# A change to a kernel

A Trainium2 kernel in raw Bass. Each change is traced through the code before it is run; then its result is given, and at the end why.

## The inputs

From the reference program:

~~~python
D_MODEL = 1024
BATCH = 1
SEQ = 512
DEPTH = 1
HEAD_DIM = 64
ROPE_DIM = HEAD_DIM // 4
ROPE_THETA = 500000.0
DIFF_HEADS = 4
DIFF_V_DIM = 2 * HEAD_DIM
NSA_HEADS = 8
NSA_KV_HEADS = 2
NSA_GROUP = NSA_HEADS // NSA_KV_HEADS
N_BRANCH = 3
CMP_BLOCK = 32
CMP_STRIDE = 16
CMP_HIDDEN = 4 * HEAD_DIM
SEL_BLOCK = 64
SEL_TOP_N = 16
WINDOW = 512
D_FF = 2816
Q_BLOCK = 128
SEL_Q_CHUNK = 64
MIX_WIDTH = DIFF_HEADS * DIFF_V_DIM + NSA_HEADS * HEAD_DIM
IN_SIZES = (DIFF_HEADS * 2 * HEAD_DIM, DIFF_HEADS * 2 * HEAD_DIM, DIFF_HEADS * DIFF_V_DIM,
            NSA_HEADS * HEAD_DIM) + (NSA_KV_HEADS * HEAD_DIM,) * 6 + (NSA_HEADS * N_BRANCH,)
IN_WIDTH = sum(IN_SIZES)
EPS = 1e-6
NEG_INF = -1e30
FORCE_SCORE = 1e9
DEPTH_2 = 2
N_MEM = 256
MIX_WIDTH_2 = D_MODEL
MEM_HEADS = 4
MEM_WIDTH = MEM_HEADS * HEAD_DIM
MAIN_WIDTH = MIX_WIDTH_2 - MEM_WIDTH
SB_HEADS = MAIN_WIDTH // HEAD_DIM
CONV_WIDTH = 3
D_FF_2 = -(-8 * D_MODEL // (3 * 256)) * 256
N_A_LAYERS = DEPTH_2 // 2
def setup_inputs(seed=0):
    out = dict(first_inputs(seed))
    for name, value in second_inputs(seed + 1).items():
        if name != "x":
            out[name + "_2"] = value
    return out
def setup_inputs(seed=0):
    import zlib
    import numpy as np
    out = dict(_drawn_inputs(seed))
    spreads = {}
    factors = {'lambda_k1': 8.0,
     'lambda_q2': 8.0,
     'cmp_pe_k': 8.0,
     'mix_norm_2': 3.147,
     'kv_norm_2': 37.273,
     'ffn_norm_2': 4.401,
     'mem_norm_2': 8.0,
     'final_norm_2': 8.23}
    for name, (base, spread) in spreads.items():
        noise = np.random.default_rng([zlib.crc32(name.encode()), seed]).standard_normal(out[name].shape)
        drawn = base * np.exp(spread * noise) if base else spread * noise
        out[name] = jnp.asarray(drawn.astype(out[name].dtype))
    for name, factor in factors.items():
        out[name] = (out[name] * factor).astype(out[name].dtype)
    return out
~~~

## The kernel

This version passes the check below. Parts that the changes do not touch are left out, as marked.

~~~python
from contextlib import ExitStack
import numpy as np
import concourse.bass as bass
from concourse import mybir
P = 128
S = 512
NT = S // P
D = 1024
KC = D // P
FF = 2816
FC = FF // P
M = 256
DH = 64
# ... lines 14 to 16 left out
NCMP = 31
NG = 2
LAMBDA_INIT = 0.2
QSCALE = DH ** -0.5
RING = 4
LOADS = RING // 2
PARTS = [("mem", 8), ("gu0", 2 * FC), ("down0", FC),
# ... lines 24 to 33 left out
GAINS = ["mem", "ff1_pre", "ff1_post", "mix_pre", "mix_post", "ff2_pre", "ff2_post",
         "mixA", "ffnA", "kv", "mixB", "ffnB", "final"]
GCOL = {g: KC * i for i, g in enumerate(GAINS)}
C_SUB = KC * len(GAINS)
C_LAM = C_SUB + 1
C_PE = C_LAM + 4
C_W2 = C_PE + 32
C_CONV = C_W2 + 256
NSMALL = C_CONV + 18
K_ONE, K_NEG, K_TRI, K_ID, K_PERM, K_MASK, K_COS, K_SIN, K_ROW = 0, 128, 256, 384, 512, 640, 768, 1280, 1792
NCONST = K_ROW + 32
B_ID, B_CAUSAL, B_STRICT, B_CMP = 0, 128, 256, 384
NCONSTB = B_CMP + NT * 32
NORMS = [("mem", KC), ("ff1_pre", KC), ("ff1_post", KC), ("mix_pre", KC),
         ("sub0", 1), ("sub1", 1), ("sub2", 1), ("sub3", 1), ("mix_post", KC), ("ff2_pre", KC),
         ("ff2_post", KC), ("mixA", KC), ("ffnA", KC), ("kv", KC), ("ffnB", KC), ("final", KC)]
NIDX, SQ0, ADD0 = {}, {}, {}
_q = _a = 0
for _i, (_name, _n) in enumerate(NORMS):
    NIDX[_name], SQ0[_name], ADD0[_name] = _i, _q, _a
    _q += _n
    _a += _n - 1
PROJ = {
    "mem": [(k, 2 * l + j) for l in range(2) for k in ("mk", "mv") for j in range(2)],
    "proj1": ([("kc", 0), ("vc", 0)] + [("dv", j) for j in range(4)] + [("vs", 0), ("vw", 0), ("gl", 0)]
              + [x for j in range(4) for x in (("dk", j), ("w1k", j))] + [("ks", 0), ("kw", 0), ("dq", 0), ("dq", 1), ("w1v", 0), ("dq", 2), ("w1v", 1), ("dq", 3), ("w1v", 2),
                 ("nq", 0), ("w1v", 3), ("nq", 1), ("nq", 2), ("nq", 3)]),
    "projA": [x for c in range(6) for x in (("cg", c), ("cu", c), ("cb", c))] + [("qa", 0), ("qa", 1)],
    "kv": [("sk", j) for j in range(6)] + [("sv", j) for j in range(6)],
    "projB": [("qb", j) for j in range(8)],
}
TURNED = ("mv", "dv", "vs", "vw", "gl", "sv")
ROTARY = ("dk", "ks", "kw", "dq", "nq")
JOBS = {}
_t = _f = _tf = _rf = 0
for _part, _units in PROJ.items():
    JOBS[_part] = []
    _n = 0
    for _u, (_kind, _j) in enumerate(_units):
        _x = dict(kind=_kind, j=_j, u=U0[_part] + _u)
        if not _kind.startswith("w1"):
            _x.update(n=_n, t=_t)
            _n += 1
            _t += 1
        if _kind in TURNED:
            _tf += 1
            _x.update(f=_f, c=_tf)
            _f += 1
        elif _kind in ROTARY:
            _rf += 1
            _x.update(f=_f, c=_rf)
            _f += 1
        JOBS[_part].append(_x)
TAKEN = {p: max(x["t"] for x in v if "t" in x) + 1 for p, v in JOBS.items()}
FLIPS = {x["f"]: x for v in JOBS.values() for x in v if "f" in x}
XN = {n: i for i, n in enumerate(
    ["mem", "ff1", "proj1", "out1", "ff2", "projA", "outA", "ffnA", "kv", "projB", "outB", "ffnB"])}
XU = {n: i for i, n in enumerate(["ff1", "mix1", "ff2", "mixA", "ffnA", "mixB", "ffnB"])}
def attention_quads(part):
    out = []
    if part == "mix1":
        for c in range(4):
# ... lines 96 to 113 stand in the diff
    return [(x, b) for i, x in enumerate(qs) for b in range(x["blocks"])
            if 4 * (i + 1) + 4 * (b + 1) // x["blocks"] - 1 + SHIFT == 4 * t + m]
def number_quads():
    plans, s, q, e, o = {}, 0, 0, 0, 0
    for part in ("mix1", "mixA", "mixB"):
        plans[part] = attention_quads(part)
# ... lines 120 to 126 stand in the diff
            e += x["blocks"]
            o += x["end"]
    return plans, s
TILE_ORDER = (3, 0, 2, 1)
ATT, NSTEP = number_quads()
QUADS = [x for part in ("mix1", "mixA", "mixB") for x in ATT[part]]
SUB_AT = 6
TILE_END = {t: n for n, t in enumerate(t for t, x in enumerate(ATT["mix1"]) if x["end"] and t >= 4)}
SHIFT = 1
LAG_P = 1
LAG_C = 2
HID_TURN = [("kw", 0), ("nq", 2)]
POOL_X_AT = 2
EARLY = 6
SIDE = {"mem": 1, "ff1": 1, "proj1": 2, "ff2": 2, "projA": 2, "ffnA": 2, "kv": 2, "ffnB": 2}
SSQ_AT = {"mem": 2, "ff1": 2, "proj1": 3, "ff2": 3, "projA": 3, "ffnA": 3, "kv": 3, "ffnB": 3}
LAG_T = 4
LAG_V = 6
SBANKS = 6
def program(nc, xT, memT, wstream, small, consts, constsb, out):
    F, R, BF = mybir.dt.float32, mybir.dt.float32r, mybir.dt.bfloat16
    ALU, ACT, AX = mybir.AluOpType, mybir.ActivationFunctionType, mybir.AxisListType
    ctx = ExitStack()
    with ctx:
        def sb(name, shape, dt=F):
            return ctx.enter_context(nc.sbuf_tensor(name, shape, dt))
        def sem(name):
            return ctx.enter_context(nc.semaphore(name))
        X = sb("X", [P, KC, S])
        XH = sb("XH", [P, KC, S], R)
        XL = sb("XL", [P, KC, S], R)
        W = sb("WORK", [P, FC, S])
        RAW = sb("RAW", [P, RING, D])
        WH = sb("WH", [P, RING, KC, P], R)
        WL = sb("WL", [P, RING, KC, P], R)
        HH = sb("HH", [P, 2, S], R)
        HL = sb("HL", [P, 2, S], R)
        RSTD = sb("RSTD", [P, S])
        LNV = sb("LNV", [P, S])
        SQ = sb("SQ", [P, 2, S])
        TMP = sb("TMP", [P, 2, S])
        Y0 = sb("Y0", [P, S])
        SUMS = sb("SUMS", [P, 2, P], R)
        ACC = sb("ACC", [P, S])
        PB = sb("PB", [P, 4, S])
        PT = sb("PT", [P, 2, S])
        CST = sb("CST", [P, NCONST])
        CSB = sb("CSB", [P, NCONSTB], BF)
        SM = sb("SM", [P, NSMALL])
        MK = sb("MK", [P, 2, 2, M])
        MV = sb("MV", [P, 2, 2, M])
        NMAX = sb("NMAX", [P, NSTEP])
        RSUM = sb("RSUM", [P, NSTEP])
        REC = sb("REC", [P, NSTEP])
        GATE = sb("GATE", [P, NT, 24])
        LAM = sb("LAM", [P, 8])
        HID = sb("HID", [P, 2, 2, 2 * NCMP])
        KCT = sb("KCT", [P, 32])
        VC = sb("VC", [32, P])
        EPSB = sb("EPSB", [P, 1])
        PS = ctx.enter_context(nc.psum_tensor("PS", [P, 8, S], F))
        Q = W
        V_DIFF = W[:, 14:18, :]
        V_SEL = W[:, 18, :].rearrange("p (t c) -> p t c", t=NT)
        V_WIN = W[:, 19, :].rearrange("p (t c) -> p t c", t=NT)
        V_SB = W[:, 14:20, :].rearrange("p a b -> p (a b)").rearrange("p (t c) -> p t c", t=NT)
        ASLOT = [PB[:, 2, :], PB[:, 3, :], W[:, 20, :], W[:, 21, :]]
        ESLOT = [PT[:, 0, :], PT[:, 1, :], TMP[:, 0, :], TMP[:, 1, :]]
        PSLOT = [PB[:, m, :] for m in range(4)] + [W[:, 20, :], W[:, 21, :], Y0[:, :], ACC[:, :]]
        Z = W[:, 16:20, :].rearrange("p a b -> p (a b)").rearrange("p (t c) -> p t c", t=2)[:, :, 0:S + 2]
        BH = HH[:, :, :].rearrange("p a b -> p (a b)")[:, 0:16 * 2 * NCMP].rearrange("p (l n) -> p l n", l=16)
        BL = HL[:, :, :].rearrange("p a b -> p (a b)")[:, 0:16 * 2 * NCMP].rearrange("p (l n) -> p l n", l=16)
        BT = PT[:, :, :].rearrange("p a b -> p (a b)")[:, 0:16 * 2 * NCMP]
        ONES, NEGS, TRI = CST[:, K_ONE:K_ONE + P], CST[:, K_NEG:K_NEG + P], CST[:, K_TRI:K_TRI + P]
        IDF, PERM = CST[:, K_ID:K_ID + P], CST[:, K_PERM:K_PERM + P]
        COS, SIN = CST[:, K_COS:K_COS + S], CST[:, K_SIN:K_SIN + S]
        CSB_IN = W[:, 8:10, :].rearrange("p a b -> p (a b)")[:, 0:NCONSTB]
        IDB = CSB[:, B_ID:B_ID + P]
        def split_x(stage, k, cols=S):
            if stage == "mem":
                c, r = 4 + k // 2, slice((k % 2) * M, (k % 2 + 1) * M)
# ... lines 208 to 221 left out
        sq_ready = sem("sq_ready")
        sq_added = sem("sq_added")
        ssq_done = sem("ssq_done")
# ... lines 225 to 243 left out
        qk_done = sem("qk_done")
        nmax_ready = sem("nmax_ready")
        exp_done = sem("exp_done")
# ... lines 247 to 249 left out
        pv_done = sem("pv_done")
        o_taken = sem("o_taken")
# ... lines 252 to 267 left out
        SBSTEPS = [(2 * c + r, j) for c in range(6) for j in range(NT - 1, -1, -1) for r in range(2)]
        def y_wait(eng, part, k):
            if part.startswith("out"):
                eng.wait_ge(unit_done, U0[part] + k + 1)
            elif k < KC - 1:
# ... lines 273 to 301 left out
        def _(pool):
# ... lines 303 to 331 left out
            first = 0
            for part, after in (("down0", "proj1"), ("out1", "gu1"), ("down1", "projA")):
                split_units(first, U0[after] + POOL_X_AT)
                first = U0[after] + POOL_X_AT
                update_x(part)
            split_units(first, U0["outB"] + RING)
# ... lines 338 to 340 left out
        def _(act):
# ... lines 342 to 367 left out
            def rstd(name, n, bank, cols=S):
                act.wait_ge(ssq_done, NIDX[name] + 1)
                act.activation(LNV[:, 0:cols], PS[:, bank, 0:cols], ACT.Ln, bias=EPSB[:, 0:1],
                               scale=1.0 / (n * P)).then_inc(ln_done, 1)
                act.wait_ge(ln_done, NIDX[name] + 1)
# ... lines 373 to 383 left out
            def post_norm(name, part):
                def ready(k):
# ... lines 386 to 389 left out
                    elif part.startswith("down"):
# ... lines 391 to 431 left out
                step(FC - 1, 1)
            def down(l):
                u0 = U0[f"down{l}"]
                act.wait_ge(h_ready, FC * (l + 1))
                turns = (FC - 2) // RING - 1
                with act.Fori(0, turns) as i:
                    for s in range(RING):
                        unit(u0 + s, i)
                        round_unit(u0 + s + RING, i)
                        act.activation(HH[:, s % 2, :],
                                       W[:, bass.ds(i * RING + (s + 2), 1), :].rearrange("p a b -> p (a b)"),
                                       ACT.Copy).then_inc(hk_hi, 1)
                for k in range(turns * RING, FC - 2):
                    unit(u0 + k)
                    round_unit(u0 + k + RING)
                    if k + 2 < FC:
                        act.activation(HH[:, k % 2, :], W[:, k + 2, :], ACT.Copy).then_inc(hk_hi, 1)
            def refill(part, n, off=0):
                for u in range(U0[part] + off, U0[part] + off + n):
                    unit(u)
                    round_unit(u + RING)
            def attention(part):
                qs = ATT[part]
                def exps(y):
                    for j in range(2 if y["kind"] == "diff" else 1):
                        s, n, q = y["s"] + j, y["n"], y["p"] // 4
                        act.wait_ge(nmax_ready, s + 1)
                        if j:
                            dst = TMP[:, y["m"] % 2, 0:n]
                            if y["p"] >= 2:
                                act.wait_ge(p_ready, y["p"] - 1)
                        else:
                            dst = PSLOT[4 * (q % 2) + y["m"]][:, 0:n]
                            if q >= 2:
                                act.wait_ge(tr_done, QUADS[q - 2]["e"] + QUADS[q - 2]["blocks"])
                        act.activation(dst, PS[:, s % 4, 0:n], ACT.Exp, bias=NMAX[:, s:s + 1],
                                       accum_out=RSUM[:, s:s + 1]).then_inc(exp_done, 1)
                def store(x, b):
                    e = x["e"] + b
                    act.wait_ge(tr_done, e + 1)
                    if e >= 2:
                        act.wait_ge(pv_done, e - 1)
                    kp = NCMP if x["kind"] == "cmp" else P
                    c = b * P if x["kind"] == "diff" else 0
                    act.activation(PT[0:kp, e % 2, c:S], PS[0:kp, 4 + e % 2, c:S],
                                   ACT.Copy).then_inc(pt_ready, 1)
                for t in range(len(qs) + 2):
                    for m in range(4):
                        for x, b in items_after(qs, t, m):
                            store(x, b)
                        if t < len(qs):
                            exps(qs[t]["members"][m])
                    if part == "mix1" and t <= len(qs):
                        finish_heads(t)
            def split_tile(n):
                i = TILE_ORDER[n]
                act.wait_ge(o_taken, 4 + n + 1)
                act.activation(XH[:, 4:8, i * P:(i + 1) * P], W[:, 4:8, i * P:(i + 1) * P],
                               ACT.Copy).then_inc(xh_ready, 1)
            def finish_heads(t):
# ... lines 492 to 497 stand in the diff
                    act.activation(XH[:, h - 2, :], W[:, h - 2, :], ACT.Copy).then_inc(xh_ready, 1)
                if 0 <= h - 1 < 4:
                    rstd(f"sub{h - 1}", 1, 7)
                if t - 3 in TILE_END:
                    split_tile(TILE_END[t - 3])
            def turn(x):
                act.wait_ge(flipped, x["f"] + 1)
                src = PS[:, 4 + x["f"] % 2, :].rearrange("p (t c) -> p t c", t=NT)
                j = x["j"]
                func = ACT.Copy
                if x["kind"] == "mv":
                    dst, src = MV[:, j // 2, :, (j % 2) * P:(j % 2 + 1) * P], src[:, 0:2, :]
                elif x["kind"] == "dv":
                    dst = V_DIFF[:, :, j * P:(j + 1) * P]
                elif x["kind"] == "vs":
                    dst = V_SEL
                elif x["kind"] == "vw":
                    dst = V_WIN
                elif x["kind"] == "sv":
                    dst = V_SB[:, :, j * P:(j + 1) * P]
                else:
                    dst, src, func = GATE[:, :, :], src[:, :, 0:24], ACT.Sigmoid
                act.activation(dst, src, func).then_inc(turned, 1)
            def round_b(kv):
                act.wait_ge(b_tmp, 16 * (kv + 1))
                act.activation(HH[:, :, :].rearrange("p a b -> p (a b)")[:, 0:32 * NCMP], BT,
                               ACT.Copy).then_inc(b_hi, 1)
            def gelu(kv):
                act.wait_ge(hid_turned, kv + 1)
                src = PS[:, 7, 0:P].rearrange("p (h n) -> p h n", h=2)[:, :, 0:2 * NCMP]
                act.activation(HID[:, kv, :, :], src, ACT.Gelu_apprx_tanh).then_inc(hid_ready, 1)
            def raw_hidden():
                act.activation(Y0[0:2 * NCMP, 0:256], PS[0:2 * NCMP, 6, 0:256], ACT.Copy).then_inc(hid_raw, 1)
            def project(part):
                jobs = JOBS[part]
                for n, x in enumerate(jobs):
                    if part == "mem" and n == EARLY:
                        act.wait_ge(x_in, 16)
                        round_x(lambda k: X[:, k, :], "ff1_pre", lambda k: None, range(4))
                    unit(x["u"])
                    round_unit(x["u"] + RING)
                    if n >= 2 and jobs[n - 2]["kind"] in TURNED:
                        turn(jobs[n - 2])
                    if x["kind"] == "vc":
                        act.wait_ge(taken, x["t"] + 1)
                        for kv in range(2):
                            for g in range(NG):
                                for par in range(2):
                                    act.dma_start(PB[par * DH:(par + 1) * DH, 2 * kv + g, 0:S - 1],
                                                  W[g * DH:(g + 1) * DH, 20 + kv, par:par + S - 1]
                                                  ).then_inc(stacked, 16)
                    if x["kind"] == "vs":
                        round_b(0)
                    if x["kind"] == "ks" or (x["kind"], x["j"]) == ("nq", 1):
                        raw_hidden()
                    if x["kind"] == "kw":
                        round_b(1)
                    if (x["kind"], x["j"]) in HID_TURN:
                        gelu(HID_TURN.index((x["kind"], x["j"])))
# ... lines 557 to 561 left out
            def mem(k):
                return W[:, k // 2, (k % 2) * M:(k % 2 + 1) * M]
# ... lines 564 to 566 left out
            round_x(mem, "mem", lambda k: None)
            for v in range(1, RING):
                round_unit(v)
            squares("mem", mem, KC, cols=M)
            rstd("mem", KC, 7, M)
            act.wait_ge(lam_sum, 1)
            act.activation(LAM[:, 2:4], PS[:, 6, 0:2], ACT.Exp).then_inc(lam_exp, 1)
            project("mem")
# ... lines 575 to 586 left out
            act.activation(KCT[:, 0:NCMP], PS[:, 6, 0:NCMP], ACT.Copy).then_inc(cmp_taken, 1)
            act.activation(VC[0:NCMP, :], PS[0:NCMP, 7, 0:P], ACT.Copy).then_inc(cmp_taken, 1)
            attention("mix1")
            split_tile(NT - 1)
# ... lines 591 to 596 left out
            pre_norm("mixA", x_updated("ff2"))
            project("projA")
            round_o(range(6), lambda k: act.wait_ge(conv_done, k + 1))
            attention("mixA")
            round_o((6, 7), lambda k: act.wait_ge(o_taken, 8 + k - 5))
            refill("outA", KC - 1)
            pre_norm("ffnA", xh_left("outA", "mixA"))
# ... lines 604 to 649 left out
        def _(pe):
# ... lines 651 to 656 left out
            def features(u, bank, stage, cols=S, first=False, i=None):
                have(u, i)
                for k in range(KC):
                    if first:
                        pe.wait_ge(xn_ready, KC * XN[stage] + k + 1)
                    mm = three(PS[:, bank, 0:cols], WH[:, u % RING, k, :], WL[:, u % RING, k, :],
                               *split_x(stage, k, cols), k == 0, k == KC - 1)
                mm.then_inc(unit_done, 1)
            def side_by_side(units, stage, cols=S):
                for u, bank in units:
                    have(u)
                for k in range(KC):
                    pe.wait_ge(xn_ready, KC * XN[stage] + k + 1)
                    for u, bank in units:
                        mm = three(PS[:, bank, 0:cols], WH[:, u % RING, k, :], WL[:, u % RING, k, :],
                                   *split_x(stage, k, cols), k == 0, k == KC - 1)
                        if k == KC - 1:
                            mm.then_inc(unit_done, 1)
            def ssq(name, bank, cols=S):
                if name.startswith("sub"):
# ... lines 677 to 681 left out
                pe.matmul(PS[:, bank, 0:cols], ONES, src, start=True, stop=True).then_inc(ssq_done, 1)
# ... lines 683 to 697 left out
            def down(l):
                u0 = U0[f"down{l}"]
                def step(k, order=range(KC), i=None):
# ... lines 701 to 704 left out
                    for c in order:
                        if k == 0 and c == 0:
                            pe.wait_ge(gu_free, FC * (l + 1))
                        mm = three(PS[:, c, :], WH[:, u % RING, c, :], WL[:, u % RING, c, :],
                                   HH[:, k % 2, :], HL[:, k % 2, :], k == 0, False)
                    mm.then_inc(unit_done, 1)
# ... lines 711 to 719 left out
                for c in range(KC + LAG_C):
                    for k, bank in ((FC - 2, c), (FC - 1, c - LAG_C)):
                        if not 0 <= bank < KC:
                            continue
                        if bank == 0:
                            pe.wait_ge(hk_ready, FC * l + k + 1)
                        mm = three(PS[:, bank, :], WH[:, (u0 + k) % RING, bank, :],
                                   WL[:, (u0 + k) % RING, bank, :], HH[:, k % 2, :], HL[:, k % 2, :],
                                   False, k == FC - 1)
                        if bank == KC - 1:
                            mm.then_inc(unit_done, 1)
                        elif k == FC - 1:
                            mm.then_inc(y_done, 1)
            def flip(x):
                f = x["f"]
                pe.wait_ge(taken, x["t"] + 1)
                if f >= 2:
                    flip_wait(pe, f - 2)
                if x["kind"] in ROTARY:
                    mm = pe.matmul(PS[:, 4 + f % 2, :], PERM, SQ[:, f % 2, :], start=True, stop=True)
                else:
                    for t in range(2 if x["kind"] == "mv" else NT):
                        mm = pe.transpose(PS[:, 4 + f % 2, t * P:(t + 1) * P], SQ[:, f % 2, t * P:(t + 1) * P], IDF)
                mm.then_inc(flipped, 1)
            def compress(x):
                kv, t, u = int(x["kind"] == "w1v"), x["j"], x["u"]
                have(u)
                if t == 0:
                    pe.wait_ge(b_ready, kv + 1)
                    if kv:
                        pe.wait_ge(hid_raw, 1)
                    else:
                        pe.wait_ge(rstd_ready, NIDX["mix_pre"] + 1)
                for n in range(4):
                    l = 4 * t + n
                    o = PS[0:2 * NCMP, 6, 0:256]
                    wh, wl = (w[:, u % RING, 2 * n:2 * n + 2, :].rearrange("p a b -> p (a b)")
                              for w in (WH, WL))
                    pe.matmul(o, BH[:, l, :], wh, start=l == 0, stop=False)
                    pe.matmul(o, BL[:, l, :], wh, start=False, stop=False)
                    mm = pe.matmul(o, BH[:, l, :], wl, start=False, stop=l == 15)
                mm.then_inc(unit_done, 1)
            def hidden_turned(kv):
                pe.wait_ge(hid_raw, kv + 1)
                for hc in range(2):
                    mm = pe.transpose(PS[:, 7, hc * DH:hc * DH + 2 * NCMP],
                                      Y0[0:2 * NCMP, hc * P:(hc + 1) * P], IDF[0:2 * NCMP, 0:2 * NCMP])
                mm.then_inc(hid_turned, 1)
            def project(part, stage, norm=None, cols=S):
                jobs = JOBS[part]
                side = SIDE.get(stage, 1) if norm else 1
                if side > 1:
                    side_by_side([(x["u"], x["n"]) for x in jobs[:side]], stage, cols)
                for i, x in enumerate(jobs):
                    if side > 1 and i < side:
                        pass
                    elif "n" not in x:
                        compress(x)
                    else:
                        if x["n"] >= 4:
                            pe.wait_ge(taken, x["t"] - 3)
                        elif part == "projB":
                            pe.wait_ge(taken, x["t"] - 3)
                        features(x["u"], x["t"] % 4 if part == "projB" else x["n"] % 4, stage, cols=cols,
                                 first=x["n"] == 0)
                    if i == SSQ_AT.get(stage, 1) - 1 and norm:
                        if part == "mem":
                            pe.wait_ge(consts_in, 32)
                        ssq(norm, 7, cols)
                        if part == "mem":
                            pe.wait_ge(lam_prod, 1)
                            pe.matmul(PS[:, 6, 0:2], ONES, LAM[:, 0:2], start=True, stop=True).then_inc(lam_sum, 1)
                    if i >= 1 and "f" in jobs[i - 1]:
                        flip(jobs[i - 1])
                    if (x["kind"], x["j"]) in HID_TURN:
                        hidden_turned(HID_TURN.index((x["kind"], x["j"])))
# ... lines 796 to 802 stand in the diff
                    pe.wait_ge(roped, 14)
# ... lines 804 to 834 stand in the diff
                c, i, n = y["chunk"], y["tile"], y["n"]
                if y["s"] >= 4:
                    pe.wait_ge(exp_done, y["s"] - 2)
                for m in range(2):
                    r = slice(DH * m, DH * m + DH)
                    pe.matmul(PS[:, (y["s"] + m) % 4, 0:n], Q[r, c, i * P:(i + 1) * P], W[r, 8 + c, 0:n],
                              start=True, stop=False)
                for m in range(2):
                    pe.matmul(PS[:, (y["s"] + m) % 4, n - P:n], IDB, CSB[:, B_CAUSAL:B_CAUSAL + P],
                              start=False, stop=True).then_inc(qk_done, 1)
            def transposes(x, b):
                e = x["e"] + b
                if e >= 2:
                    pe.wait_ge(pt_ready, e - 1)
# ... lines 849 to 855 stand in the diff
                    src = PSLOT[4 * (x["q"] % 2) + y["m"]]
                    mm = pe.transpose(PS[0:kp, 4 + e % 2, n * P:(n + 1) * P], src[:, b * P:b * P + kp], IDF)
                mm.then_inc(tr_done, 1)
            def values(part, x, b):
                e, h = x["e"] + b, x["half"]
                c = x["members"][0]["chunk"]
                pe.wait_ge(pt_ready, e + 1)
                if x["first"] and h == 0 and b == 0 and x["o"] >= 2:
                    pe.wait_ge(o_taken, x["o"] - 1)
                if x["o"] == 5:
                    pe.wait_ge(ln_done, NIDX["sub3"] + 1)
                if x["o"] == 0:
# ... lines 868 to 888 stand in the diff
                for t in range(len(qs) + 2):
# ... lines 890 to 895 stand in the diff
                        for item in items:
                            if len(late) == 2:
                                values(part, *late.pop(0))
                            transposes(*item)
                            late.append(item)
                        if part == "mix1" and m == 2 and 1 <= t - SUB_AT <= 4:
                            h = t - SUB_AT - 1
                            pe.wait_ge(o_taken, 4)
                            if h:
                                pe.wait_ge(ln_done, NIDX["sub0"] + h)
                            ssq(f"sub{h}", 7)
            def output(part, stage, order=range(KC)):
                for j in range(KC):
                    u = U0[part] + j
                    have(u)
                    for n, k in enumerate(order):
                        if j == 0:
                            all8 = part == "out1" and k >= 4
                            pe.wait_ge(xn_ready, KC * XN[stage] + (KC if all8 else n + 1))
                        mm = three(PS[:, j, :], WH[:, u % RING, k, :], WL[:, u % RING, k, :],
                                   XH[:, k, :], XL[:, k, :], n == 0, n == KC - 1)
                        if part != "out1" and j == KC - 1 and k < KC - 1:
                            mm.then_inc(xh_used, 1)
                    mm.then_inc(unit_done, 1)
            project("mem", "mem", "mem", M)
            pe.wait_ge(taken, TAKEN["mem"])
            gate_up(0, "ff1")
            down(0)
            ssq("ff1_post", 0)
            project("proj1", "proj1", "mix_pre")
            w2 = SM[:, C_W2:C_W2 + 256].rearrange("p (v h d) -> p v h d", v=2, h=2)
            pe.wait_ge(hid_ready, 2)
            for g in range(NG):
                n = slice(g * NCMP, (g + 1) * NCMP)
                for hc in range(2):
                    pe.matmul(PS[g * DH:(g + 1) * DH, 6, 0:NCMP], w2[:, 0, hc, :], HID[:, 0, hc, n],
                              start=hc == 0, stop=hc == 1)
            for g in range(NG):
                n = slice(g * NCMP, (g + 1) * NCMP)
                for hc in range(2):
                    mm = pe.matmul(PS[0:NCMP, 7, g * DH:(g + 1) * DH], HID[:, 1, hc, n], w2[:, 1, hc, :],
                                   start=hc == 0, stop=hc == 1)
            mm.then_inc(cmp_done, 1)
            pe.wait_ge(turned, FLIPS[JOBS["proj1"][8]["f"]]["c"])
            pe.wait_ge(masks_ready, 1)
            attention("mix1")
            output("out1", "out1")
            ssq("mix_post", 0)
            gate_up(1, "ff2")
            down(1)
            ssq("ff2_post", 0)
            project("projA", "projA", "mixA")
            pe.wait_ge(taken, TAKEN["projA"])
            attention("mixA")
            output("outA", "outA")
            gate_up(2, "ffnA")
            down(2)
            project("kv", "kv", "kv")
            project("projB", "projB")
            pe.wait_ge(taken, TAKEN["projB"])
            pe.wait_ge(turned, FLIPS[max(FLIPS)]["c"])
            n = len(SBSTEPS)
            def sb_scores(t):
# ... lines 959 to 961 left out
                r = slice(DH * (h % 2), DH * (h % 2) + DH)
                pe.matmul(PS[:, t % SBANKS, 0:S - j * P], W[r, 8 + h // 2, j * P:(j + 1) * P],
                          Q[r, h // 2, j * P:S], start=True, stop=True).then_inc(sb_qk, 1)
            def sb_tail(t):
# ... lines 966 to 968 left out
                bank = PS[:, t % SBANKS, :]
                for n in range(NT - j):
                    col, width, m = n * P, w - n * P, SUMS[:, 1 if n == 0 else 0, :]
                    for part in (XH, XL):
                        pe.matmul(bank[:, col:w], m, part[:, (t - 2 * n) % 8, 0:width], start=False,
                                  stop=False, skip_group_check=True)
                pe.matmul(bank[:, 0:P], IDB, CSB[:, B_STRICT:B_STRICT + P], start=False, stop=True,
                          skip_group_check=True).then_inc(sb_tri, 1)
            def sb_values(t):
# ... lines 978 to 981 left out
                if h % 2 == 0 and j == NT - 1 and c >= 2:
                    pe.wait_ge(sb_o, c - 1)
                r = slice(DH * (h % 2), DH * (h % 2) + DH)
                pe.matmul(PS[r, 6 + c % 2, j * P:S], V_SB[:, j, h * DH:(h + 1) * DH], ASLOT[t % 4][:, 0:w],
                          start=j == NT - 1, stop=j == 0, skip_group_check=True).then_inc(sb_pv, 1)
# ... lines 987 to 1005 left out
        def _(dve):
# ... lines 1007 to 1028 left out
            def gate_up(l):
                u0 = U0[f"gu{l}"]
                dve.wait_ge(rstd_ready, NIDX[PRE[l]] + 1)
# ... lines 1032 to 1060 left out
            def post(name, part, update, stage, nxt):
# ... lines 1062 to 1064 left out
                dve.wait_ge(rstd_ready, NIDX[name] + 1)
                x0 = KC * XU[update]
# ... lines 1067 to 1075 left out
            def add_y(part, stage, nxt):
                for k in range(KC + 1):
# ... lines 1078 to 1082 left out
                    elif k >= 2:
# ... lines 1084 to 1096 left out
            def build_b(kv):
# ... lines 1098 to 1100 left out
                for l in range(16):
                    src = PB[:, 2 * kv:2 * kv + 2, 2 * l:2 * l + 16 * (NCMP - 1) + 1:16]
                    dve.tensor_scalar(BT[:, 2 * NCMP * l:2 * NCMP * (l + 1)].rearrange("p (g c) -> p g c", g=NG), src,
                                      SM[:, C_PE + 16 * kv + l:C_PE + 16 * kv + l + 1], None,
                                      ALU.add).then_inc(b_tmp, 1)
            def low_b(kv):
                dve.wait_ge(b_hi, kv + 1)
                dve.tensor_tensor(HL[:, :, :].rearrange("p a b -> p (a b)")[:, 0:32 * NCMP], BT,
                                  HH[:, :, :].rearrange("p a b -> p (a b)")[:, 0:32 * NCMP].bitcast(F),
                                  ALU.subtract).then_inc(b_ready, 1)
            def conv(x, bank):
# ... lines 1112 to 1114 left out
                if x["kind"] == "cg":
                    dve.tensor_tensor(W[:, 12 + c % 2, :], rs, bank, ALU.mult).then_inc(taken, 1)
                elif x["kind"] == "cu":
                    dve.tensor_tensor(TMP[:, 0, :], rs, bank, ALU.mult).then_inc(taken, 1)
# ... lines 1119 to 1125 left out
                else:
                    dve.tensor_tensor(TMP[:, 1, :], rs, bank, ALU.mult).then_inc(taken, 1)
# ... lines 1128 to 1130 left out
            def project(part, norm, cols=S):
                dve.wait_ge(rstd_ready, NIDX[norm] + 1)
                jobs = JOBS[part]
                rs = RSTD[:, 0:cols]
                for i, x in enumerate(jobs + [dict(kind="end")]):
                    kind, j = x["kind"], x.get("j")
                    if part == "mem" and i == EARLY:
                        for k in range(4):
                            low("ff1", "ff1_pre", k, X[:, k, :])
                    if "t" in x:
                        dve.wait_ge(unit_done, x["u"] + 1)
                        bank = PS[:, x["t"] % 4 if part == "projB" else x["n"] % 4, 0:cols]
# ... lines 1143 to 1146 left out
                        if kind in ("cg", "cu", "cb"):
                            conv(x, bank)
                        elif kind in ("dq", "nq"):
                            dve.scalar_tensor_tensor(SQ[:, x["f"] % 2, :], bank, QSCALE, rs,
                                                     ALU.mult, ALU.mult).then_inc(taken, 1)
                        elif "f" in x:
                            dve.tensor_tensor(SQ[:, x["f"] % 2, 0:cols], rs, bank, ALU.mult).then_inc(taken, 1)
                        elif kind in ("qa", "qb"):
                            dve.scalar_tensor_tensor(W[:, j + (6 if kind == "qa" else 0), :], bank, QSCALE, rs,
                                                     ALU.mult, ALU.mult).then_inc(taken, 1)
                        else:
                            dst = {"mk": lambda: MK[:, j // 2, j % 2, :], "kc": lambda: W[:, 20, :],
                                   "vc": lambda: W[:, 21, :], "sk": lambda: W[:, 8 + j, :]}[kind]()
                            dve.tensor_tensor(dst, rs, bank, ALU.mult).then_inc(taken, 1)
# ... lines 1161 to 1172 left out
            def attention(part):
                qs = ATT[part]
                members = [y for x in qs for y in x["members"]]
                def maximum(y):
                    for j in range(2 if y["kind"] == "diff" else 1):
                        s = y["s"] + j
                        dve.wait_ge(qk_done, s + 1)
                        dve.tensor_reduce(NMAX[:, s:s + 1], PS[:, s % 4, 0:y["n"]], AX.X, ALU.max,
                                          negate=True).then_inc(nmax_ready, 1)
                def scale(y):
                    s, n = y["s"], y["n"]
                    p = PSLOT[4 * (y["p"] // 4 % 2) + y["m"]][:, 0:n]
                    if y["kind"] == "diff":
                        dve.wait_ge(exp_done, s + 2)
# ... lines 1187 to 1192 left out
                    dve.wait_ge(exp_done, s + 1)
                    chain(dve.reciprocal(REC[:, s:s + 1], RSUM[:, s:s + 1]))
                    if y["kind"] == "mem":
                        dve.tensor_scalar(p, p, REC[:, s:s + 1], None, ALU.mult).then_inc(p_ready, 1)
                    else:
                        dve.tensor_scalar(p, p, REC[:, s:s + 1], GATE[:, y["tile"], y["gate"]:y["gate"] + 1],
                                          ALU.mult, ALU.mult).then_inc(p_ready, 1)
                def take(x):
                    dve.wait_ge(pv_done, x["e"] + x["blocks"])
                    bank = PS[:, 6 + x["o"] % 2, :]
                    y = x["members"][0]
                    if x["kind"] in ("diff", "mem"):
                        dst = W[:, y["chunk"], :]
                    else:
                        dst = W[:, 4:8, y["tile"] * P:(y["tile"] + 1) * P]
                        bank = bank.rearrange("p (c s) -> p c s", c=4)
                    dve.tensor_copy(dst, bank).then_inc(o_taken, 1)
                for i in range(len(members) + 8):
                    if i < len(members):
                        maximum(members[i])
                    if 0 <= i - LAG_P < len(members):
                        scale(members[i - LAG_P])
# ... lines 1215 to 1217 left out
                    if i % 4 == 3 and t >= 2 and qs[t - 2]["end"]:
                        take(qs[t - 2])
# ... lines 1220 to 1224 left out
            def finish_heads(t):
# ... lines 1226 to 1229 left out
                if 0 <= h < 4:
                    dve.wait_ge(rstd_ready, NIDX[f"sub{h}"] + 1)
# ... lines 1232 to 1244 left out
            def mem(k):
                return W[:, k // 2, (k % 2) * M:(k % 2 + 1) * M]
            for k in range(KC):
                low("mem", "mem", k, mem(k))
            add_squares("mem", M)
            dve.wait_ge(consts_in, 32)
            dve.tensor_copy(CSB[:, :], CSB_IN).then_inc(masks_ready, 1)
# ... lines 1252 to 1255 left out
            project("mem", "mem", M)
# ... lines 1257 to 1265 left out
            chain(dve.tensor_tensor(g0, g0, CST[:, K_ROW:K_ROW + 32].rearrange("p (t h) -> p t h", t=NT),
                                    ALU.mult))
            attention("mix1")
            low_tile(NT - 1)
# ... lines 1270 to 1272 left out
            post("ff2_post", "down1", "ff2", "projA", "mixA")
            for s in range(2):
                chain(dve.memset(Z[:, s, 0:2], 0.0))
            project("projA", "mixA")
            low_o("outA", range(6))
            attention("mixA")
# ... lines 1279 to 1321 left out
            dve.wait_ge(rstd_ready, NIDX["final"] + 1)
# ... lines 1323 to 1338 left out
def make_constants():
# ... lines 1340 to 1345 left out
    for b in (0, DH):
# ... lines 1347 to 1354 left out
    for b in (0, 8, DH, DH + 8):
        c[b:b + 8, K_COS:K_COS + S] = np.cos(ang)
        c[b:b + 8, K_SIN:K_SIN + S] = np.sin(ang)
    tok = r[:, None] + P * np.arange(NT)[None, :]
# ... lines 1359 to 1361 left out
    b[:, B_CAUSAL:B_CAUSAL + P] = np.where(r[None, :] <= r[:, None], 0.0, NEG)
    b[:, B_STRICT:B_STRICT + P] = np.where(r[:, None] < r[None, :], 0.0, NEG)
    end = 16 * np.arange(32) + 31
    for t in range(NT):
        b[:, B_CMP + 32 * t:B_CMP + 32 * t + 32] = np.where(end[None, :] <= (P * t + r)[:, None], 0.0, NEG)
    return c, b
def kernel(**inputs):
# ... lines 1369 to 1372 left out
    pair = np.concatenate([np.r_[DH * c:DH * (c + 1), DH * (c + 4):DH * (c + 5)] for c in range(4)])
# ... lines 1374 to 1376 left out
    blocks = {"kc": kc, "vc": vc, "dv": dv, "vs": vs, "vw": vw, "gl": gl, "dk": dk, "ks": ks, "kw": kw,
              "dq": dq, "nq": nq}
    blocks = {k: column_units(v) for k, v in blocks.items()}
    blocks["w1k"], blocks["w1v"] = compress_units(a["cmp_k_w1"][0]), compress_units(a["cmp_v_w1"][0])
    proj1 = np.stack([blocks[k][j] for k, j in PROJ["proj1"]])
# ... lines 1382 to 1401 left out
    gains = {"mem": a["mem_norm_2"], "ff1_pre": a["ff1_norm_pre"][0], "ff1_post": a["ff1_norm_post"][0],
             "mix_pre": a["mix_norm_pre"][0], "mix_post": a["mix_norm_post"][0],
             "ff2_pre": a["ff2_norm_pre"][0], "ff2_post": a["ff2_norm_post"][0],
             "mixA": a["mix_norm_2"][0], "ffnA": a["ffn_norm_2"][0], "kv": a["kv_norm_2"],
# ... lines 1406 to 1409 left out
    small += [a[n][0].reshape(2, P, DH).transpose(1, 0, 2).reshape(P, P) for n in ("cmp_k_w2", "cmp_v_w2")]
# ... lines 1411 to 1413 left out
    arrays = {
        "xT": a["x"][0].T.reshape(KC, P, S).transpose(1, 0, 2).reshape(P, KC * S),
        "memT": a["mem_2"][0].T.reshape(KC, P, M).transpose(1, 0, 2).reshape(P, KC * M),
# ... lines 1417 to 1420 left out
    args = [nc.dram_tensor(k, v.shape, mybir.dt.from_np(v.dtype), kind="ExternalInput").ap()
            for k, v in arrays.items()]
    args.append(nc.dram_tensor("outT", (P, KC, S), mybir.dt.float32, kind="ExternalOutput").ap())
# ... lines 1424 to 1427 left out
~~~

## The check

Each version is built for the chip and then run in the instruction-level simulator with its race detector on. The run must end, and the outputs must be finite and agree with the reference within bounds. A version can fail by a data race, a semaphore race, a deadlock, NaN or inf, wrong values, a read of memory that it has not written, or a refusal by the build. The simulator fills memory that was never written with NaN and refuses most reads of bytes that still belong to an earlier tile.

## Change 1, to the kernel above

~~~diff
--- before.py
+++ after.py
@@ -96,18 +96,20 @@
             out.append(dict(kind="diff", half=0, blocks=NT, first=True, last=True, end=True,
                             members=[dict(chunk=c, tile=i, blocks=i + 1) for i in range(NT - 1, -1, -1)]))
         for i in TILE_ORDER:
-            for g in range(NG):
+            for half in range(2):
                 for b, kind in enumerate(("sel", "cmp", "win")):
                     nb = 1 if kind == "cmp" else i + 1
-                    out.append(dict(kind=kind, half=g, blocks=nb, first=b == 0, last=b == 2,
-                                    end=b == 2 and g == NG - 1,
-                                    members=[dict(chunk=4 + r, tile=i, blocks=nb, gate=3 * (r + 4 * g) + BRANCH[kind])
-                                             for r in range(4)]))
+                    out.append(dict(kind=kind, half=half, blocks=nb, first=b == 0, last=b == 2,
+                                    end=b == 2 and half == 1,
+                                    members=[dict(chunk=4 + r, tile=i, blocks=nb, side=g,
+                                                  gate=3 * (r + 4 * g) + BRANCH[kind])
+                                             for r in (2 * half, 2 * half + 1) for g in range(NG)]))
     else:
         for c in range(6, 8):
-            for h in range(2):
-                out.append(dict(kind="mem", half=h, blocks=M // P, first=True, last=True, end=h == 1,
-                                members=[dict(chunk=c, tile=i, blocks=M // P) for i in range(NT)]))
+            for half in range(2):
+                out.append(dict(kind="mem", half=half, blocks=M // P, first=True, last=True, end=half == 1,
+                                members=[dict(chunk=c, tile=i, blocks=M // P, side=h)
+                                         for i in (2 * half, 2 * half + 1) for h in range(2)]))
     return out
 BRANCH = {"cmp": 0, "sel": 1, "win": 2}
 def items_after(qs, t, m):
@@ -120,7 +122,7 @@
         for x in plans[part]:
             x["q"], x["e"], x["o"] = q, e, o
             for m, y in enumerate(x["members"]):
-                y.update(kind=x["kind"], half=x["half"], p=4 * q + m, s=s, m=m,
+                y.update(kind=x["kind"], p=4 * q + m, s=s, m=m,
                          n=NCMP if x["kind"] == "cmp" else y["blocks"] * P)
                 s += 2 if x["kind"] == "diff" else 1
             q += 1
@@ -492,6 +494,8 @@
                 h = t - SUB_AT
                 if 0 <= h < 4:
                     act.wait_ge(o_taken, h + 1)
+                    if h:
+                        act.wait_ge(ssq_done, NIDX[f"sub{h - 1}"] + 1)
                     squares(f"sub{h}", lambda k: W[:, h, :], 1)
                 if 0 <= h - 2 < 4:
                     act.wait_ge(sub_ready, h - 1)
@@ -796,7 +800,6 @@
                 if "f" in jobs[-1]:
                     flip(jobs[-1])
             def scores(part, y):
-                c, h, i = y["chunk"], y["half"], y["tile"]
                 if part == "mix1" and y["s"] == 0:
                     pe.wait_ge(roped, 10)
                 if y["p"] == 4 * 4:
@@ -804,31 +807,34 @@
                     pe.wait_ge(cmp_taken, 2)
                 if y["kind"] == "diff":
                     pair_scores(y)
-                    return
-                for m in range(1):
-                    s, n = y["s"] + m, y["n"]
-                    if s >= 4:
-                        pe.wait_ge(exp_done, s - 3)
-                    half = m if y["kind"] == "diff" else h
-                    r = slice(DH * half, DH * half + DH)
-                    q = Q[r, c, i * P:(i + 1) * P]
-                    if y["kind"] == "diff":
-                        k = W[r, 8 + c, 0:n]
-                    elif y["kind"] == "sel":
+            def two_scores(part, ys):
+                kind, n, s = ys[0]["kind"], ys[0]["n"], ys[0]["s"]
+                if s >= 4:
+                    pe.wait_ge(exp_done, s - 2)
+                for y in ys:
+                    c, i = y["chunk"], y["tile"]
+                    r = slice(DH * y["side"], DH * y["side"] + DH)
+                    if kind == "sel":
                         k = W[r, 12, 0:n]
-                    elif y["kind"] == "win":
+                    elif kind == "win":
                         k = W[r, 13, 0:n]
-                    elif y["kind"] == "cmp":
+                    elif kind == "cmp":
                         k = KCT[r, 0:n]
                     else:
                         k = MK[r, 0 if part == "mixA" else 1, c - 6, :]
-                    masked = y["kind"] != "mem"
-                    mm = pe.matmul(PS[:, s % 4, 0:n], q, k, start=True, stop=not masked)
-                    if y["kind"] == "cmp":
-                        mm = pe.matmul(PS[:, s % 4, 0:n], IDB, CSB[:, B_CMP + 32 * i:B_CMP + 32 * i + n],
+                    mm = pe.matmul(PS[:, y["s"] % 4, 0:n], Q[r, c, i * P:(i + 1) * P], k, start=True,
+                                   stop=kind == "mem")
+                    if kind == "mem":
+                        mm.then_inc(qk_done, 1)
+                if kind == "mem":
+                    return
+                for y in ys:
+                    i = y["tile"]
+                    if kind == "cmp":
+                        mm = pe.matmul(PS[:, y["s"] % 4, 0:n], IDB, CSB[:, B_CMP + 32 * i:B_CMP + 32 * i + n],
                                        start=False, stop=True)
-                    elif masked:
-                        mm = pe.matmul(PS[:, s % 4, n - P:n], IDB, CSB[:, B_CAUSAL:B_CAUSAL + P],
+                    else:
+                        mm = pe.matmul(PS[:, y["s"] % 4, n - P:n], IDB, CSB[:, B_CAUSAL:B_CAUSAL + P],
                                        start=False, stop=True)
                     mm.then_inc(qk_done, 1)
             def pair_scores(y):
@@ -849,7 +855,7 @@
                 for y in x["members"]:
                     if b >= y["blocks"]:
                         continue
-                    n = y["tile"] if x["kind"] == "diff" else y["m"]
+                    n = y["tile"] if x["kind"] == "diff" else 2 * y["side"] + y["m"] // 2
                     if b == 0:
                         pe.wait_ge(p_ready, y["p"] + 1)
                     kp = NCMP if x["kind"] == "cmp" else P
@@ -868,21 +874,25 @@
                     pe.wait_ge(cmp_taken, 2)
                 bank = 6 + x["o"] % 2
                 kp = NCMP if x["kind"] == "cmp" else P
-                f = slice(h * DH, (h + 1) * DH)
-                o, n = PS[f, bank, :], 0
+                start, stop = x["first"] and b == 0, x["last"] and b == x["blocks"] - 1
                 if x["kind"] == "diff":
-                    v, o, n = V_DIFF[:, b, c * P:(c + 1) * P], PS[:, bank, b * P:S], b * P
-                elif x["kind"] == "cmp":
-                    v = VC[0:NCMP, f]
-                elif x["kind"] == "sel":
-                    v = V_SEL[:, b, f]
-                elif x["kind"] == "win":
-                    v = V_WIN[:, b, f]
-                else:
-                    f = slice((c - 6) * P + h * DH, (c - 6) * P + (h + 1) * DH)
-                    v = MV[:, 0 if part == "mixA" else 1, b, f]
-                pe.matmul(o, v, PT[0:kp, e % 2, n:S], start=x["first"] and b == 0,
-                          stop=x["last"] and b == x["blocks"] - 1, skip_group_check=True).then_inc(pv_done, 1)
+                    pe.matmul(PS[:, bank, b * P:S], V_DIFF[:, b, c * P:(c + 1) * P], PT[:, e % 2, b * P:S],
+                              start=start, stop=stop, skip_group_check=True).then_inc(pv_done, 1)
+                    return
+                for g in range(2):
+                    f, w = slice(g * DH, (g + 1) * DH), S // 2
+                    o = PS[f, bank, h * w:(h + 1) * w]
+                    if x["kind"] == "cmp":
+                        v = VC[0:NCMP, f]
+                    elif x["kind"] == "sel":
+                        v = V_SEL[:, b, f]
+                    elif x["kind"] == "win":
+                        v = V_WIN[:, b, f]
+                    else:
+                        v = MV[:, 0 if part == "mixA" else 1, b, (c - 6) * P + g * DH:(c - 6) * P + (g + 1) * DH]
+                    mm = pe.matmul(o, v, PT[0:kp, e % 2, g * w:(g + 1) * w], start=start, stop=stop,
+                                   skip_group_check=True)
+                mm.then_inc(pv_done, 1)
             def attention(part):
                 qs = ATT[part]
                 late = []
@@ -890,6 +900,8 @@
                     for m in range(4):
                         if t < len(qs):
                             scores(part, qs[t]["members"][m])
+                            if qs[t]["kind"] != "diff" and m % 2 == 0:
+                                two_scores(part, qs[t]["members"][m:m + 2])
                         items = items_after(qs, t, m)
                         if late and (len(late) == 2 or not items):
                             values(part, *late.pop(0))
~~~

### Trace

1. Hunks in order.
- `attention_quads`: sel/cmp/win quads hold chunks 4+2·half and 5+2·half, each with sides 0 and 1; mem quads hold two tiles with two sides; new key `side`.
- `number_quads`: members lose `half`.
- ACT `finish_heads`: new wait on `ssq_done` before `squares(sub h)`.
- PE `scores`: single path removed; `two_scores` writes banks `s%4` and `(s+1)%4`, waits on `exp_done`, increments `qk_done`.
- PE `transposes`: column block `n` in bank `4+e%2` changes.
- PE `values`: two matmuls into bank `6+o%2`, partitions by g, columns by h; one `pv_done`.
- PE `attention`: `two_scores` called at m = 0 and 2.

2. Numbering. Diff members take two values of s each, so the diff quads use s = 0..31 and the first sel quad has s = 32..35, p = 16..19. Every quad starts at s divisible by 4, so the pairs use banks (0,1) and (2,3). Member order is (r0,g0),(r0,g1),(r1,g0),(r1,g1). No printed line reads `y["half"]` after the change; `values` uses `x["half"]`, which stays. `y["side"]` is read only on the non-diff branch. At p = 16, `scores` waits on `roped` 14 and `cmp_taken` 2 before `two_scores` runs at the same m.

3. Score banks free? At s = 32 `pe.wait_ge(exp_done, s - 2)` waits for 30, meaning exps 0..29 have finished. Banks 0 and 1 last held s = 28 and 29. At s = 34 the wait is 32, covering 30 and 31. The DVE maximum of those steps precedes the exps through `nmax_ready`. mix1 ends at 32 + 24·4 = 128; mixA starts at s = 128, wait 126, same arithmetic. Both banks are released.

4. `qk_done` counts. Masked kinds increment on the two mask matmuls in member order; mem increments on each score matmul. One increment per s, so `dve.wait_ge(qk_done, s + 1)` keeps its meaning. The Trainium skill, page TensorE: Matmul & The Clock Gate, states that matmuls complete in program order. The two score matmuls use row groups 0-63 and 64-127 but target different banks. A mask matmul follows its own start=True in the same bank, which the other member's start does not touch.

5. Can the earlier issue deadlock? Member 1's scores move from m = 1 to m = 0 and need `exp_done` s−2 for pair base s, that is the exp of member 1 of the previous quad (or member 1 of this quad at m = 2). With SHIFT = 1, items of quad i fall at slot 4(i+1) + 4(b+1)//blocks. ACT at slot (t,1) first runs the stores of items at (t,1), then exps member 1. Those stores wait on `tr_done` of transposes that PE issues in slot (t,1), before slot (t,2), and on `pv_done` e−1, which PE issues before transposes e through `len(late) == 2`. PE at (t,2) therefore waits only on work it has already enabled. The old code had member s+1 wait for `exp_done` s−2 one slot later; `p_ready` for transposes at slot 4(i+2) needs scale of quad i, long enabled. No cycle appears.

6. Data mapping, NSA. Transposes place m = 0..3 at n = 0, 2, 1, 3, so PT columns 0:256 hold side 0 (r0, r1) and 256:512 hold side 1. `values` with g writes `PS[f, bank, h*w:(h+1)*w]`: partitions 64g.., columns 256h + 128·(r−2h) = 128r. `take` reads the bank as `(c s)` with c = 4 into `W[:, 4:8, tile]`: chunk 4+r, side g, as before. Gate 3(r+4g)+branch matches head r+4g. K rows `r` and V columns `f` both follow the group g.

7. Data mapping, mem. Members (i0,h0),(i0,h1),(i1,h0),(i1,h1) give n = 2·side + (i − 2·half). Output columns 256·half + 128·(i−2·half) = 128i, partitions by head g; V columns (c−6)·128 + 64g. `dst = W[:, y["chunk"], :]` receives tokens in order.

8. Written-bits. Half 1's start=True clears the bits of the whole bank on the quadrants written. The Trainium skill, page PSUM — Partial Sum Buffer, states that only bits are cleared, over bank × written quadrants, and data stays. Is half 0 complete by then? The quad order is half 0: sel, cmp, win, then half 1; `values` pops `late` in item order. Are items of neighbouring quads interleaved? For tile 3: sel (4 blocks, index i) slots 4i+5..4i+8; cmp slot 4(i+1)+8; win slots 4(i+2)+5..+8 = 4i+13..4i+16, after cmp at 4i+12. Order follows e, so half 0 finishes first. Within a call g = 0 writes partitions 0-63 and g = 1 writes 64-127: different quadrants, so the second start leaves the first's bits. Every column of a group is written by its start matmul.

9. Output bank reuse. `o` advances only at `end`; the wait `o_taken` o−1 at first, h = 0, b = 0 precedes both matmuls. `take` waits on `pv_done` e+blocks of the end quad, incremented on the g = 1 matmul, last in order. The ACT store waits on `pv_done` e−1, after both readers of `PT[e%2]`. The `ln_done` wait at o = 5 is unchanged. The two value matmuls are column tiles at partitions 0 and 64 with the same rows; M = 64, N = 256, legal. For cmp K = 31, in the same bank after K = 128 matmuls, on the engine's ordered queue.

10. Does `take` overwrite Q still needed? Tile i's `W[:, 4:8, tile]` is read by scores of the tile's six quads, all before the last `pv_done`. For mem, chunk c is read by both halves before `take`. Within a quad, the scores of members 1 and 3 moved one slot earlier.

11. New ACT wait. `squares(sub h)` at t = 6+h waits for ssq(sub h−1), issued by PE at t = 6+h, m = 2, after `o_taken` 4 and `ln_done` of sub h−2. ACT's rstd(sub h−2) ran in `finish_heads(t−1)`. The existing rstd(sub h−1) in the same call waits on the identical value `NIDX+1`, so the wait only moves earlier, past squares(h) and the XH copy. Does ssq(h−1) need either? Its lines 677-681 are left out; the printed waits name neither. The wait protects the squares buffer from overwrite while PE reads it.

12. PSLOT reuse: ACT waits on `tr_done` of quad q−2's last block, independent of member order; `p_ready` p+1 is unchanged. No new buffers are allocated.

13. Weighing. Counts, bank releases, mappings and bit clearing all close. The riskiest new access is the second score matmul into bank (s+1)%4, issued one slot earlier, closed by `pe.wait_ge(exp_done, s - 2)`; next is half 1's start in a bank holding half 0's result, closed by item order. The version is expected to pass.

Verdict before the run: it passes the check (chance of passing: 85 in 100).

### Result

The version passed the check. It also gave the right result on a Trainium2 chip.

## Why change 1 passed

A near version failed with a data race:

~~~text
RaceCondition: Single-core race (core 0)
WRITE(SQ) without proper synchronization with prior op READ(SQ) which is PE instruction #2740, but this WRITE is only synchronized with PE instructions through #2737.
Prior Instruction I-5083 :  PE Matmult wait:S[sq_ready]>=35 out=[dt.float32@PS_set+3584:[[4096, 128], [1, 512]]] in=[dt.float32@SQ_set:[[1024, 128], [1, 512]], dt.float32@CST_set:[[1824, 128], [1, 128]]] start_tensor_calc=True stop_tensor_calc=True tile_size=(128, 128) tile_position=(0, 0)  update:S[ssq_done]++1
[cut]
~~~

From that version to this one:

~~~diff
--- before.py
+++ after.py
@@ -495,4 +495,6 @@
                 if 0 <= h < 4:
                     act.wait_ge(o_taken, h + 1)
+                    if h:
+                        act.wait_ge(ssq_done, NIDX[f"sub{h - 1}"] + 1)
                     squares(f"sub{h}", lambda k: W[:, h, :], 1)
                 if 0 <= h - 2 < 4:
~~~

The weak place is `SQ`. ACT's `squares(f"sub{h}", ...)` at t = 6+h overwrites what PE's `ssq` of sub h−1 reads; PE issues that `ssq` at the same t, m = 2.

Before the change, member 3's scores were issued at m = 3, after that `ssq`. ACT reached `finish_heads(t)` only through `qk_done` and `nmax_ready` for member 3. The Trainium skill, page TensorE: Matmul & The Clock Gate, states that matmuls complete in program order, so that chain covered the read. `two_scores` moves member 3 to m = 2, ahead of `ssq`, and the chain is lost.

A `store` at slot 4t+3 still covers it through `tr_done`. Slots 31 (quad 6) and 35 (quad 7) have one. Slot 39 has none, because the one-block cmp quad 8 lands on slot 40. That leaves h = 3 uncovered.

The message agrees: I-5083 reads `SQ`, writes `PS_set+3584` (bank 7) and waits `sq_ready>=35`, while `SQ0["sub2"]` is 34. The writer is cut from the message and is likely `squares("sub3")`.

The rule comes from the message: a write must be synchronized with the earlier read. `act.wait_ge(ssq_done, NIDX[f"sub{h - 1}"] + 1)`, value 7 at h = 3, waits on that matmul's own increment. The near version on a chip: not run.

The trace in hindsight. Step 5 is false in one detail: at m = 2 the pair base is the quad's third s, so `exp_done` s−2 reaches member 3 of the previous quad, not member 1 of this quad. The real wait is the weaker one, so its finding of no cycle stands. Step 11 decided it: the wait "protects the squares buffer from overwrite while PE reads it". That rested on the left-out bodies of `squares` and `ssq`; the message confirms the buffer is `SQ` and that `ssq` waits on `sq_ready`. Step 11 did not find why the wait became necessary, namely member 3's scores moving ahead of `ssq` with slot 39 empty. Step 13 therefore ranked the score banks and the written-bits above the place where the near version raced. Step 5's slot "4(i+2)" covers one-block quads only; four-block quads start at 4i+5. The finished run settles step 5's deadlock doubt, and the correct outputs support steps 6 to 8.

To carry over. When a change issues matmuls earlier in a hand-synchronized PE stream, list the PE reads that used to precede them and check whether another engine's overwrite of those buffers was ordered only through the moved matmul's semaphore. Run every trip, since other waits may cover some trips and miss one.
